# A change to a kernel

A Trainium2 kernel in Tile. Each change is traced through the code before it is run; then its result is given, and at the end why.

## The inputs

From the reference program:

~~~python
D_MODEL = 1024
BATCH = 1
SEQ = 256
DEPTH = 2
D_CONV = D_MODEL // 2
D_POOL = D_MODEL // 2
CONV_K = 31
POOL_WINDOWS = (2, 4, 8, 16)
N_POOL_GROUPS = len(POOL_WINDOWS)
POOL_GROUP = D_POOL // N_POOL_GROUPS
POOL_OUT_GROUP = D_MODEL // N_POOL_GROUPS
N_BRANCHES = 2
D_IN = 2 * D_CONV + D_POOL + N_BRANCHES * D_MODEL
N_EXPERT_GROUPS = 4
EXPERTS_PER_GROUP = 8
N_EXPERTS = N_EXPERT_GROUPS * EXPERTS_PER_GROUP
TOP_K = 2
D_EXPERT = D_MODEL // 4
N_MOD = 6
EPS = 1e-6
kernel_name = "hybrid_conformer_pool_hmoe_adaln"
_drawn_inputs = setup_inputs
def setup_inputs(seed: int = 0) -> dict:
    key = jax.random.key(seed)
    ks = jax.random.split(key, 24)
    f32 = jnp.float32
    nrm = lambda k, shape, scale: (jax.random.normal(k, shape, f32) * scale)
    return {
        "x": nrm(ks[0], (BATCH, SEQ, D_MODEL), 1.0),
        "c": nrm(ks[1], (BATCH, D_MODEL), 1.0),
        "mixer_norm_g": 1.0 + nrm(ks[2], (DEPTH, D_MODEL), 0.05),
        "w_ada": nrm(ks[3], (DEPTH, D_MODEL, N_MOD * D_MODEL), 0.5 * D_MODEL ** -0.5),
        "b_ada": nrm(ks[4], (DEPTH, N_MOD * D_MODEL), 0.02),
        "w_in": nrm(ks[5], (DEPTH, D_MODEL, D_IN), D_MODEL ** -0.5),
        "conv_w": nrm(ks[6], (DEPTH, CONV_K, D_CONV), CONV_K ** -0.5),
        "conv_b": nrm(ks[7], (DEPTH, D_CONV), 0.02),
        "conv_ln_g": 1.0 + nrm(ks[8], (DEPTH, D_CONV), 0.05),
        "conv_ln_b": nrm(ks[9], (DEPTH, D_CONV), 0.02),
        "w_conv_out": nrm(ks[10], (DEPTH, D_CONV, D_MODEL), D_CONV ** -0.5),
        "b_conv_out": nrm(ks[11], (DEPTH, D_MODEL), 0.02),
        "pool_w": nrm(ks[12], (DEPTH, N_POOL_GROUPS, POOL_GROUP, POOL_OUT_GROUP), POOL_GROUP ** -0.5),
        "pool_scale": 1.0 + nrm(ks[13], (DEPTH, D_MODEL), 0.1),
        "w_out": nrm(ks[14], (DEPTH, D_MODEL, D_MODEL), D_MODEL ** -0.5),
        "ffn_norm_g": 1.0 + nrm(ks[15], (DEPTH, D_MODEL), 0.05),
        "w_router_group": nrm(ks[16], (DEPTH, D_MODEL, N_EXPERT_GROUPS), D_MODEL ** -0.5),
        "b_router_group": nrm(ks[17], (DEPTH, N_EXPERT_GROUPS), 0.01),
        "w_router_expert": nrm(ks[18], (DEPTH, D_MODEL, N_EXPERTS), D_MODEL ** -0.5),
        "b_router_expert": nrm(ks[19], (DEPTH, N_EXPERTS), 0.01),
        "w_expert_gate": nrm(ks[20], (DEPTH, N_EXPERTS, D_MODEL, D_EXPERT), D_MODEL ** -0.5),
        "w_expert_up": nrm(ks[21], (DEPTH, N_EXPERTS, D_MODEL, D_EXPERT), D_MODEL ** -0.5),
        "w_expert_down": nrm(ks[22], (DEPTH, N_EXPERTS, D_EXPERT, D_MODEL), D_EXPERT ** -0.5),
        "final_norm_g": 1.0 + nrm(ks[23], (D_MODEL,), 0.05),
    }
def setup_inputs(seed=0):
    import zlib
    import numpy as np
    out = dict(_drawn_inputs(seed))
    spreads = {}
    factors = {'mixer_norm_g': 2.668,
     'conv_b': 5.169,
     'conv_ln_g': 3.905,
     'conv_ln_b': 7.336,
     'b_conv_out': 6.111,
     'b_router_group': 25.222,
     'b_router_expert': 19.291}
    for name, (base, spread) in spreads.items():
        noise = np.random.default_rng([zlib.crc32(name.encode()), seed]).standard_normal(out[name].shape)
        drawn = base * np.exp(spread * noise) if base else spread * noise
        out[name] = __import__('jax').numpy.asarray(drawn.astype(out[name].dtype))
    for name, factor in factors.items():
        out[name] = (out[name] * factor).astype(out[name].dtype)
    return out
~~~

## The kernel

This version passes the check below. Parts that the changes do not touch are left out, as marked.

~~~python
from contextlib import ExitStack
import concourse.bass as bass
import concourse.tile as tile
from concourse import mybir
from concourse._compat import with_exitstack
F32 = mybir.dt.float32
F32R = mybir.dt.float32r
BF = mybir.dt.bfloat16
I32 = mybir.dt.int32
U32 = mybir.dt.uint32
AF = mybir.ActivationFunctionType
OP = mybir.AluOpType
AX = mybir.AxisListType
E = mybir.EngineType
PSUM = bass.MemoryType.PSUM
P = 128
D = 1024
KC = D // P
SEQ = 256
TT = SEQ // P
DEPTH = 2
DCONV = 512
CONV_K = 31
WINDOWS = (2, 4, 8, 16)
NG = 4
EPG = 8
NE = NG * EPG
DE = 256
EPS = 1e-6
CAP = 64
SPC = 256
NCHUNK = NE * CAP // SPC
RING = 13
NSLOT = RING + 2
RC = 8 + NE
BIG = 3.0e38
TAPS1, TAPS2 = 7, 6
ON_DVE = {0, 2, 4, 6, 8, 30, 32, 34, 36, 38}
@with_exitstack
def trunk(ctx, tc, x, c, mixer_norm_g, w_ada, b_ada, w_in, conv_w, conv_b, conv_ln_g, conv_ln_b,
          w_conv_out, b_conv_out, pool_w, pool_scale, w_out, ffn_norm_g,
          w_router_group, b_router_group, w_router_expert, b_router_expert,
          w_expert_gate, w_expert_up, w_expert_down, final_norm_g, out):
    nc = tc.nc
    cst = ctx.enter_context(tc.tile_pool(name="cst", bufs=1))
    ring = ctx.enter_context(tc.tile_pool(name="ring", bufs=RING))
    work = ctx.enter_context(tc.tile_pool(name="work", bufs=1))
    two = ctx.enter_context(tc.tile_pool(name="two", bufs=2))
    psA = ctx.enter_context(tc.tile_pool(name="psA", bufs=2, space=PSUM))
    psB = ctx.enter_context(tc.tile_pool(name="psB", bufs=2, space=PSUM))
    psT = ctx.enter_context(tc.tile_pool(name="psT", bufs=1, space=PSUM))
    psD = ctx.enter_context(tc.tile_pool(name="psD", bufs=3, space=PSUM))
    def pa(shape):
        return psA.tile(shape, F32, name="pa", tag="pa")
    def pb(shape):
        return psB.tile(shape, F32, name="pb", tag="pb")
    def pt(shape):
        return psT.tile(shape, F32, name="pt", tag="pt")
    def pd(shape):
        return psD.tile(shape, F32, name="pd", tag="pd")
    stream = []
    order = {}
    ordinal = []
    tiles = {}
    small = []
    extra = {}
    state = {"issued": 0, "done": -1, "mixers": -1}
    def plan(key, src, shape, slot=None):
        order[key] = len(stream)
        ordinal.append((ordinal[-1] if ordinal else 0) + (slot is None))
        stream.append((key, src, shape, slot))
    def trickle():
        if small:
            dst, src = small.pop(0)
            nc.sync.dma_start(out=dst, in_=src)
    def fits(i):
        key, _, _, slot = stream[i]
        if slot is None:
            return ordinal[i] - (ordinal[state["done"]] if state["done"] >= 0 else 0) <= RING
        return extra.get(slot, -1) <= state["done"] and state["mixers"] >= key[1]
    def issue():
        while state["issued"] < len(stream) and fits(state["issued"]):
            key, src, (a, b), slot = stream[state["issued"]]
            if slot is None:
                t = ring.tile([P, 2048], F32, name="wt", tag="wt")
            else:
                t = work.tile([P, 2048], F32, name="wx", tag=slot)
                extra[slot] = state["issued"]
            v = t[:, :a * b].rearrange("p (a b) -> p a b", b=b)
            nc.sync.dma_start(out=v, in_=src)
            tiles[key] = v
            state["issued"] += 1
            trickle()
    def need(*keys):
        return [tiles[k] for k in keys]
    def done(key):
        state["done"] = max(state["done"], order[key])
        issue()
    def plan_ada(l, m):
        v = w_ada[l].rearrange("(p k) n -> p k n", k=KC)
        for i in range(4):
            plan(("ada", l, m, i), v[:, 2 * i:2 * i + 2, m * D:(m + 1) * D], (2, D))
    def plan_in(l, g):
        v = w_in[l].rearrange("(p k) n -> p k n", k=KC)
        for i in range(2):
            if g < 2:
                c = g * 512 + i * 256
                yield ("in", l, g, i), v[:, :, c:c + 256], (KC, 256)
            else:
                yield ("in", l, g, i), v[:, 4 * i:4 * i + 4, g * 512:(g + 1) * 512], (4, 512)
    def plan_out(l):
        for nm, w, n in (("co", w_conv_out, 2), ("wo", w_out, 4)):
            v = w[l].rearrange("(j p) n -> p j n", p=P)
            for i in range(n):
                plan((nm, l, i), v[:, 2 * i:2 * i + 2, :], (2, D))
    def plan_pair(l, e):
        ents = []
        for nm, w in (("eg", w_expert_gate), ("eu", w_expert_up)):
            for j in range(2):
                ents.append(((nm, l, e + j), w[l, e + j].rearrange("(p k) h -> p k h", k=KC), (KC, DE)))
        for j in range(2):
            ents.append((("ed", l, e + j), w_expert_down[l, e + j].rearrange("(j p) n -> p j n", p=P), (2, D)))
        for i, (key, src, shape) in enumerate(ents):
            q = 3 * e + i
            slot = {RING: "X0", RING + 1: "wh"}.get(q % NSLOT) if q < 3 * NE - NSLOT else None
            plan(key, src, shape, slot)
    groups = [1, 0, 2, 5, 6, 3, 4]
    pre = {0: [(0, 0), (0, 1)], 1: []}
    fill = {0: {1: [(0, 2)]}, 1: {0: [(1, 2)]}}
    in_seq = {}
    late = {l: [(l, 3), (l, 4)] for l in range(DEPTH)}
    post = {0: [(0, 5), (1, 0), (1, 1)], 1: [(1, 5)]}
    for l in range(DEPTH):
        for a in pre[l]:
            plan_ada(*a)
        ents = [e for g in groups for e in plan_in(l, g)]
        ents[1], ents[2] = ents[2], ents[1]
        in_seq[l] = [e[0] for e in ents]
        for n, e in enumerate(ents):
            plan(*e)
            for a in fill[l].get(n, []):
                plan_ada(*a)
            if n == 12:
                plan(("pw", l), pool_w[l].rearrange("g c o -> c g o"), (4, 256))
        for a in late[l]:
            plan_ada(*a)
        plan_out(l)
        for a in post[l]:
            plan_ada(*a)
        for e in range(0, NE, 2):
            plan_pair(l, e)
    cT = cst.tile([P, KC], F32, name="cT")
    nc.scalar.dma_start(out=cT, in_=c[0].rearrange("(p k) -> p k", k=KC))
    xs = cst.tile([P, TT, D], F32, name="xs")
    for tt in range(TT):
        nc.scalar.dma_start(out=xs[:, tt, :], in_=x[0, tt * P:(tt + 1) * P, :])
    ident = cst.tile([P, P], F32, name="ident")
    ones = cst.tile([P, P], F32, name="ones")
    tri = cst.tile([P, P], BF, name="tri")
    onesb = cst.tile([P, P], BF, name="onesb")
    Q = cst.tile([P, 2, P], F32, name="Q")
    jmp = work.tile([P, P], I32, name="jmp", tag="xn")
    nc.gpsimd.iota(jmp, pattern=[[1, P]], base=0, channel_multiplier=-1)
    nc.vector.tensor_scalar(ident, jmp, 0.0, None, op0=OP.is_equal)
    nc.vector.tensor_scalar(tri, jmp, 0.0, None, op0=OP.is_gt)
    nc.vector.memset(ones, 1.0)
    nc.vector.memset(onesb, 1.0)
    nc.vector.memset(Q, 0.0)
    for j in range(4):
        nc.vector.memset(Q[32 * j:32 * j + 1, j // 2, :], 1.0)
    io32c = cst.tile([P, NE], F32, name="io32c")
    iog = cst.tile([P, NG, EPG], F32, name="iog")
    eb = cst.tile([P, NE], BF, name="eb")
    io32 = cst.tile([P, NE], F32, name="io32")
    io256 = cst.tile([P, SPC], F32, name="io256")
    ioch = cst.tile([P, NCHUNK], F32, name="ioch")
    for t, n, step in ((io32c, NE, CAP), (io32, NE, 1), (io256, SPC, 1), (ioch, NCHUNK, SPC)):
        nc.gpsimd.iota(t, pattern=[[step, n]], base=CAP if t is io32c else 0, channel_multiplier=0,
                       allow_small_or_imprecise_dtypes=True)
    nc.gpsimd.iota(iog, pattern=[[1, NG], [0, EPG]], base=0, channel_multiplier=0,
                   allow_small_or_imprecise_dtypes=True)
    nc.vector.tensor_scalar(eb, io32, float(CAP) / P, None, op0=OP.mult)
    mhalf = cst.tile([P, 2], F32, name="mhalf")
    nc.vector.memset(mhalf, -0.5)
    deps = cst.tile([P, 1], F32, name="deps")
    nc.vector.memset(deps, EPS)
    rc16 = cst.tile([P, 4, 16], F32, name="rc16")
    io16 = cst.tile([P, 16], F32, name="io16")
    nc.gpsimd.iota(io16, pattern=[[1, 16]], base=1, channel_multiplier=0,
                   allow_small_or_imprecise_dtypes=True)
    for gi, w in enumerate(WINDOWS):
        nc.vector.tensor_scalar(rc16[:, gi, :], io16, float(w), None, op0=OP.min)
    nc.vector.reciprocal(rc16, rc16)
    cact = cst.tile([P, KC], F32, name="cact")
    cb = cst.tile([P, KC, 32], F32, name="cb")
    nc.scalar.activation(cact, cT, AF.Silu)
    nc.vector.tensor_copy(cb, cact[:, :, None].to_broadcast([P, KC, 32]))
    L = [{} for _ in range(DEPTH)]
    def small_ada(l):
        s = L[l]
        s["bcol"] = cst.tile([P, 6, KC], F32, name=f"bcol{l}")
        small.append((s["bcol"], b_ada[l].rearrange("(m p k) -> p m k", p=P, k=KC)))
        for nm, v in (("mg", mixer_norm_g), ("fg", ffn_norm_g)):
            s[nm] = cst.tile([P, KC], F32, name=f"{nm}{l}")
            small.append((s[nm], v[l].rearrange("(p k) -> p k", k=KC)))
        for nm in ("A1", "B1", "A2", "B2"):
            s[nm] = cst.tile([P, KC], F32, name=f"{nm}{l}")
    def small_mix(l):
        s = L[l]
        rt = work.tile([P, 2 * P + D], F32, name="rows", tag="hT")
        rows = rt[:, :2 * P].rearrange("p (a c) -> p a c", c=P)
        nc.gpsimd.memset(rows, 0.0)
        s["brow"] = rt[:, 2 * P:]
        for z in (0, 64):
            small.append((s["brow"][z:z + 1, :], b_ada[l:l + 1, 2 * D:3 * D]))
        small.append((rows[:124, 0, :], conv_w[l].rearrange("k (j c) -> (k j) c", c=P)))
        o = 0
        for v in (conv_b, conv_ln_g, conv_ln_b, b_conv_out, pool_scale):
            n = v.shape[1] // P
            small.append((rows[o:o + n, 1, :], v[l].rearrange("(j c) -> j c", c=P)))
            o += n
        s["wr"] = wr = work.tile([P, KC, RC], F32, name="wr")
        nc.gpsimd.memset(wr, 0.0)
        small.append((wr[:, :, :NG], w_router_group[l].rearrange("(p k) g -> p k g", k=KC)))
        small.append((wr[:, :, EPG:], w_router_expert[l].rearrange("(p k) g -> p k g", k=KC)))
        s["br"] = work.tile([P, RC], F32, name="br")
        nc.gpsimd.memset(s["br"], -BIG)
        small.append((s["br"][:, :NG], b_router_group[l:l + 1, :].to_broadcast([P, NG])))
        small.append((s["br"][:, EPG:], b_router_expert[l:l + 1, :].to_broadcast([P, NE])))
        s["rows"] = rows
    def vec_cols(l):
        s = L[l]
        p = pt([P, 2, P])
        for i in range(2):
            nc.tensor.transpose(p[:, i, :], s["rows"][:, i, :], ident)
        col = work.tile([P, 152], F32, name="cols")
        nc.vector.tensor_copy(col[:, :124], p[:, 0, :124])
        nc.vector.tensor_copy(col[:, 124:], p[:, 1, :28])
        s["cw"] = col[:, :124].rearrange("p (k j) -> p k j", j=4)
        s["cb"], s["lg"], s["lb"] = (col[:, i:i + 4] for i in (124, 128, 132))
        s["bo"], s["ps"] = (col[:, i:i + 8] for i in (136, 144))
    def halves(v, h):
        return v.rearrange("p (m k) -> p m k", k=KC)[:, :, 4 * h:4 * h + 4]
    pending = []
    def flush(keep=None):
        held = []
        while pending:
            m, f = pending.pop(0)
            if m == keep:
                held.append((m, f))
            else:
                f()
        pending.extend(held)
    def ada(l, m):
        ada_mm(l, m)
        flush()
    def ada_mm(l, m):
        for _ in ada_gen(l, m):
            pass
    def ada_gen(l, m):
        s = L[l]
        row = m in (2, 5)
        ps = pd([P, 512])
        for i in range(4):
            w, = need(("ada", l, m, i))
            for a in range(2):
                for h in range(2):
                    j = 64 * h + 32 * a
                    nc.tensor.matmul(ps[j:j + 32, :], cb[:, 2 * i + a, :], halves(w[:, a, :], h),
                                     start=i == 0, stop=i == 3)
                    yield
            done(("ada", l, m, i))
        part = two.tile([P, 512], F32, name="part", bufs=3)
        nc.scalar.copy(part, ps)
        if row:
            pv = part.rearrange("p (m k) -> p m k", k=4)
            for h in range(2):
                r = slice(64 * h, 64 * h + 1)
                nc.gpsimd.tensor_tensor(pv[r], pv[r], halves(s["brow"][r], h), op=OP.add)
        def fin():
            if row:
                s["g1" if m == 2 else "g2"] = g = work.tile([P, D], F32, name="gb")
                for h in range(2):
                    p = pd([P, 512])
                    nc.tensor.matmul(p, Q[:, h, :], part, start=True, stop=True)
                    nc.scalar.copy(halves(g, h), p)
                return
            p = pt([P, 4, P])
            pk = part.rearrange("p (m k) -> p k m", k=4)
            for k in range(4):
                nc.tensor.transpose(p[:, k, :], pk[:, k, :], ident)
            nm = {0: "B1", 1: "A1", 3: "B2", 4: "A2"}[m]
            nc.vector.tensor_reduce(out=s[nm].rearrange("p (h k) -> p k h", h=2),
                                    in_=p[:, :, ::32].rearrange("p k (h a) -> p k h a", h=2), axis=AX.X, op=OP.add)
            nc.vector.tensor_tensor(s[nm], s[nm], s["bcol"][:, m, :], op=OP.add)
            if nm[0] == "A":
                nc.vector.scalar_tensor_tensor(s[nm], s[nm], 1.0, s["mg" if nm == "A1" else "fg"],
                                               op0=OP.add, op1=OP.mult)
        pending.append((m, fin))
    def square(tt, h, dst, ss):
        hs = slice(h * 512, (h + 1) * 512)
        nc.scalar.activation(dst[:, hs], xs[:, tt, hs], AF.Square, scale=float(D) ** -0.5, accum_out=ss[:, h:h + 1])
    def rms_scale(tt, dst, ss=None):
        if ss is None:
            ss = two.tile([P, 2], F32, name="ss")
            for h in range(2):
                square(tt, h, dst, ss)
        sm = two.tile([P, 1], F32, name="sm")
        nc.vector.scalar_tensor_tensor(sm, ss[:, 0:1], ss[:, 1:2], deps, op0=OP.add, op1=OP.add)
        rs = two.tile([P, 1], F32, name="rs", bufs=4)
        nc.gpsimd.tensor_tensor(rs, sm, mhalf[:, :1], op=OP.pow)
        return rs
    def rms(tt, dst):
        nc.vector.tensor_scalar(dst, xs[:, tt, :], rms_scale(tt, dst), None, op0=OP.mult)
    def transposes(tt, xn, hT, A, B):
        v = xn[:, tt, :].rearrange("p (m k) -> p k m", k=KC)
        for h in range(2):
            p = (pa if h == 0 else pb)([P, 4, P])
            for kk in range(4):
                nc.tensor.transpose(p[:, kk, :], v[:, 4 * h + kk, :], ident)
# ... lines 321 to 328 left out
    def mm3(o, ah, al, bh, bl, start, stop):
        nc.tensor.matmul(o, ah, bh, start=start, stop=False, skip_group_check=True)
        nc.tensor.matmul(o, ah, bl, start=False, stop=False, skip_group_check=True)
        nc.tensor.matmul(o, al, bh, start=False, stop=stop, skip_group_check=True)
    def mixer(l, mix):
        s = L[l]
        xn = work.tile([P, TT, D], F32, name="xn")
        hT = work.tile([P, 2, KC, SEQ], F32R, name="hhl", tag="big")
        for tt in range(TT):
            rms(tt, xn[:, tt, :])
        for h in range(2):
            ft = (mix, work)[h].tile([P, TT, 4, P], F32, name="hf", tag=("acc", "t1")[h])
            for tt in range(TT):
                v = xn[:, tt, :].rearrange("p (m k) -> p k m", k=KC)
                ts = slice(tt * P, (tt + 1) * P)
                p = (pa if h == 0 else pb)([P, 4, P])
                f = ft[:, tt]
                for kk in range(4):
# ... lines 347 to 353 left out
                        nc.vector.tensor_scalar(f[:, kk, :], p[:, kk, :], s["A1"][:, k:k + 1], s["B1"][:, k:k + 1],
                                                op0=OP.mult, op1=OP.add)
# ... lines 356 to 358 left out
        vpad = work.tile([P, 4, 30 + SEQ], F32, name="vpad")
        upad = work.tile([P, 4, 16 + SEQ], F32, name="upad", tag="gb")
        nc.gpsimd.memset(vpad[:, :, :30], 0.0)
        nc.gpsimd.memset(upad[:, :, :16], 0.0)
        sg = work.tile([P, 4, SEQ], F32, name="sg", tag="t1")
        acc = mix.tile([P, 4, SEQ], F32, name="acc")
        st = {}
        seq = in_seq[l] + [("co", l, i) for i in range(2)] + [("wo", l, i) for i in range(4)]
        bufs = [tuple(work.tile([P, 2, 1024], F32R, name=nm, tag=tag) for nm, tag in pair)
                for pair in ((("whi0", "xn"), ("wlo0", "wl0")), (("whi1", "wh"), ("wlo1", "wl1")))]
        sp = {}
        def do_split(n, hf):
            if n >= len(seq):
                return
            w = tiles[seq[n]]
            b = w.shape[2] // 2
            hi, lo = sp[n, hf] = [t[:, hf, :].rearrange("p (a b) -> p a b", b=b) for t in bufs[n % 2]]
            wv = w[:, :, hf * b:(hf + 1) * b]
            nc.scalar.copy(hi, wv)
            eng = nc.vector if 2 * n + hf in ON_DVE else nc.gpsimd
            eng.tensor_tensor(lo, wv, hi.bitcast(F32), op=OP.subtract)
            if hf:
                done(seq[n])
        def mms(n, hf):
            hi, lo = sp.pop((n, hf))
            if n < 4:
# ... lines 385 to 417 left out
        def conv(q):
            c = 0 if q < 4 else min(TAPS1 * (q - 4), 26) if q < 8 else 26 + TAPS2 * (q - 8)
            d = 0 if q < 4 else min(TAPS1 * (q - 3), 26) if q < 8 else 26 + TAPS2 * (q - 7)
            for t, j in taps[c:26 if q == 7 else d]:
                src = vpad[:, j, t:t + SEQ]
                w = s["cw"][:, t, j:j + 1]
                if t == 0:
                    nc.vector.tensor_scalar(acc[:, j, :], src, w, s["cb"][:, j:j + 1], op0=OP.mult, op1=OP.add)
                else:
                    nc.vector.scalar_tensor_tensor(acc[:, j, :], src, w, acc[:, j, :], op0=OP.mult, op1=OP.add)
        n16 = 16 + SEQ
        def pw_of(i):
            return st["pw"][:, 3:7] if i % 2 else st["pw"][:, 0:4]
        def pool_sum(i):
            if i == 0:
                st["pw"] = work.tile([P, 7, n16], F32, name="pw", tag="hT")
            prev = pw_of(i - 1) if i else upad
            d = 1 << i
            lo = (1, 3, 7, 16)[i]
            nc.gpsimd.tensor_tensor(pw_of(i)[:, i:, lo:], prev[:, i:, lo:], prev[:, i:, lo - d:n16 - d], op=OP.add)
        def pool_mean(i):
            if i == 0:
                st["pooled"] = work.tile([P, 4, SEQ], F32, name="pooled", tag="t1")
            cur = pw_of(i)
            nc.vector.scalar_tensor_tensor(st["pooled"][:, i, 16:], cur[:, i, 32:], 1.0 / WINDOWS[i], upad[:, i, 32:],
                                           op0=OP.mult, op1=OP.subtract)
            f = two.tile([P, 16], F32, name="f16")
            nc.vector.tensor_tensor(f, cur[:, i, 16:32], rc16[:, i, :], op=OP.mult)
            nc.vector.tensor_tensor(st["pooled"][:, i, :16], f, upad[:, i, 16:32], op=OP.subtract)
        def pool_out(m2):
            pw = tiles["pw", l]
            p = pd([P, 2, SEQ])
            for q in range(2):
                nc.tensor.matmul(p[:, q, :], pw[:, m2, q * P:(q + 1) * P], st["pooled"][:, m2, :],
                                 start=True, stop=True)
            for q in range(2):
                m = 2 * m2 + q
                nc.vector.scalar_tensor_tensor(st["mixed"][:, m, :], p[:, q, :], s["ps"][:, m:m + 1],
                                               st["mixed"][:, m, :], op0=OP.mult, op1=OP.mult)
        def ln_a():
            pm = pd([P, SEQ])
            for j in range(4):
                nc.tensor.matmul(pm, ones, acc[:, j, :], start=j == 0, stop=j == 3)
            nc.vector.scalar_tensor_tensor(acc, pm[:, None, :].to_broadcast([P, 4, SEQ]), -1.0 / DCONV, acc,
                                           op0=OP.mult, op1=OP.add)
            sq = work.tile([P, 4, SEQ], F32, name="sq", tag="vpad")
            nc.scalar.activation(sq, acc, AF.Square)
            st["sq"] = sq
        def ln_b():
            pv = pt([P, TT])
            for tt in range(TT):
                for j in range(4):
                    nc.tensor.matmul(pv[:, tt:tt + 1], st["sq"][:, j, tt * P:(tt + 1) * P], ones[:, :1],
                                     start=j == 0, stop=j == 3)
            ve = two.tile([P, TT], F32, name="ve")
            nc.vector.tensor_scalar(ve, pv, 1.0 / DCONV, EPS, op0=OP.mult, op1=OP.add)
            rs = two.tile([P, TT], F32, name="rs2")
            nc.gpsimd.tensor_tensor(rs, ve, mhalf, op=OP.pow)
            rb = work.tile([P, TT, P], F32, name="rb", tag="vpad")
            for tt in range(TT):
                nc.vector.tensor_scalar(rb[:, tt, :], ones, rs[:, tt:tt + 1], None, op0=OP.mult)
            st["rb"] = rb
        def ln_c():
            pr = pd([P, SEQ])
            for tt in range(TT):
                nc.tensor.matmul(pr[:, tt * P:(tt + 1) * P], st["rb"][:, tt, :], ident, start=True, stop=True)
            nc.vector.tensor_tensor(acc, acc, pr[:, None, :].to_broadcast([P, 4, SEQ]), op=OP.mult)
            ah = work.tile([P, 4, SEQ], F32R, name="ah", tag="vpad")
            al = work.tile([P, 4, SEQ], F32R, name="al", tag="t1")
            for j in range(4):
                nc.scalar.activation(acc[:, j, :], acc[:, j, :], AF.Silu, bias=s["lb"][:, j:j + 1],
                                     scale=s["lg"][:, j:j + 1])
                nc.scalar.copy(ah[:, j, :], acc[:, j, :])
                nc.vector.tensor_tensor(al[:, j, :], acc[:, j, :], ah[:, j, :].bitcast(F32), op=OP.subtract)
            st["ah"], st["al"] = ah, al
        with tc.manual_schedule(engines={E.PE, E.DVE, E.Activation, E.Pool}):
            for n in range(2):
                for hf in range(2):
                    do_split(n, hf)
            for n in range(14):
                if n == 6:
                    st["mixed"] = work.tile([P, 8, SEQ], F32, name="mixed", tag="X0")
                if n == 10:
                    st["ga"] = work.tile([P, 8, SEQ], F32, name="ga", tag="hT")
                for hf in range(2):
                    mms(n, hf)
                    if n == 0 and hf == 1:
                        vec_cols(l)
                    if n == 11:
                        for m2 in (2 * hf, 2 * hf + 1):
                            pool_out(m2)
                        if hf:
                            done(("pw", l))
                    if n == 13:
                        (ln_b, ln_c)[hf]()
                    conv(2 * n + hf)
                    if hf == 0 and 7 <= n <= 10:
                        pool_mean(n - 7)
                    do_split(n + 2, hf)
                    if hf == 0 and 6 <= n <= 9:
                        pool_sum(n - 6)
                if n == 12:
                    ln_a()
                evac(n)
                if n % 2:
                    flush(2 if n < 11 else None)
                for a in fill[l].get(n, []):
                    ada_mm(*a)
                if n == 7 and l + 1 < DEPTH:
                    small_ada(l + 1)
            for a in late[l]:
                ada_mm(*a)
            mhl = work.tile([P, 2, 8, SEQ], F32R, name="mhl", tag="big")
            ah, al = st["ah"], st["al"]
            cps = [(pa if q % 2 == 0 else pb)([P, 2, SEQ]) for q in range(4)]
            mt4 = mix.tile([P, 4, SEQ], F32, name="mt4", tag="acc")
            def mixed(m2):
                for q in (2 * m2, 2 * m2 + 1):
                    t = mt4[:, q % 4, :]
                    nc.vector.scalar_tensor_tensor(t, cps[q // 2][:, q % 2, :], s["bo"][:, q:q + 1], st["ga"][:, q, :],
                                                   op0=OP.add, op1=OP.mult)
                    nc.gpsimd.tensor_tensor(t, st["mixed"][:, q, :], t, op=OP.add)
                for q in (2 * m2, 2 * m2 + 1):
                    t = mt4[:, q % 4, :]
                    nc.scalar.copy(mhl[:, 0, q, :], t)
                    nc.vector.tensor_tensor(mhl[:, 1, q, :], t, mhl[:, 0, q, :].bitcast(F32), op=OP.subtract)
            for i in range(2):
                for m in range(8):
                    hi, lo = sp[14 + i, m // 4]
                    ms = slice(m % 4 * P, (m % 4 + 1) * P)
                    for jj in range(2):
                        j = 2 * i + jj
                        mm3(cps[m // 2][:, m % 2, :], hi[:, jj, ms], lo[:, jj, ms], ah[:, j, :], al[:, j, :],
                            j == 0 and m % 2 == 0, j == 3)
                    if i == 1 and m in (1, 4):
                        mixed(m // 2 if m == 1 else 1)
                    if m % 4 == 3:
                        do_split(16 + i, m // 4)
                if i == 0:
                    flush()
            ps = [[pd([P, 512]), pd([P, 512])], [pd([P, 512]), pt([P, 512])]]
            def out_mm(i, tt, hs=range(2)):
                ts = slice(tt * P, (tt + 1) * P)
                for h in hs:
                    hi, lo = sp[16 + i, h]
                    for mm in range(2):
                        m = 2 * i + mm
                        mm3(ps[tt][h], mhl[:, 0, m, ts], mhl[:, 1, m, ts], hi[:, mm, :], lo[:, mm, :], m == 0, m == 7)
            def out_add(tt, hs=range(2)):
                for h in hs:
                    hs = slice(h * 512, (h + 1) * 512)
                    t = two.tile([P, 512], F32, name="ot", tag="part", bufs=3)
                    nc.vector.tensor_tensor(t, ps[tt][h], s["g1"][:, hs], op=OP.mult)
                    nc.vector.tensor_tensor(xs[:, tt, hs], xs[:, tt, hs], t, op=OP.add)
            for i in range(2):
                mixed(i + 2)
                for tt in range(TT):
                    out_mm(i, tt)
                    if tt == 1:
                        do_split(18 + i, 0)
                        do_split(18 + i, 1)
            router_prep(l)
        return out_mm, out_add
    def router_prep(l):
        s = L[l]
        b2 = work.tile([P, KC, RC], F32, name="b2", tag="t1")
        nc.vector.tensor_tensor(b2, s["wr"], s["B2"][:, :, None].to_broadcast([P, KC, RC]), op=OP.mult)
        b2s = two.tile([P, RC], F32, name="b2s", bufs=1)
        nc.vector.tensor_reduce(out=b2s, in_=b2.rearrange("p k e -> p e k"), axis=AX.X, op=OP.add)
        p = pd([P, RC])
        nc.tensor.matmul(p, ones, b2s, start=True, stop=True)
        s["lb2"] = work.tile([P, RC], F32, name="lb2")
        nc.vector.tensor_tensor(s["lb2"], p, s["br"], op=OP.add)
        nc.vector.tensor_tensor(s["wr"], s["wr"], s["A2"][:, :, None].to_broadcast([P, KC, RC]), op=OP.mult)
    def route(l, moe, out_mm, out_add):
        s = L[l]
        xT = work.tile([P, KC, SEQ], F32, name="xT", tag="hT")
        xhl = work.tile([P, 2, TT, D], F32R, name="xhl", tag="big")
        scr = work.tile([P, TT, D], F32, name="scr", tag="xn")
        rtile = work.tile([P, 4 * (30 + SEQ)], F32, name="rtile", tag="vpad")
        rtop = [0]
        def rt(name, shape, dt=F32):
            n = 1
            for d in shape[1:]:
                n *= d
            w = n // 2 if dt == BF else n
            v = rtile[:, rtop[0]:rtop[0] + w]
            rtop[0] += w
            if dt != F32:
                v = v.bitcast(dt)
            return v.rearrange(*{2: ("p a -> p a",), 3: ("p (a b) -> p a b",), 4: ("p (a b c) -> p a b c",)}[len(shape)],
                               **dict(zip("abc"[:len(shape) - 2], shape[1:-1])))
        lg = rt("lg", [P, TT, RC])
        gm = rt("gm", [P, TT, 8])
# ... lines 612 to 618 left out
        O = rt("O", [P, TT, 2, NE])
# ... lines 620 to 623 left out
        slot = rt("slot", [P, TT, 2])
        G2 = work.tile([P, 2, TT, SPC], F32R, name="G2", tag="t1")
        rss = []
        rp = []
        gens = [ada_gen(*a) for a in post[l]]
        def fill(n):
            while n and gens:
                if next(gens[0], 0) == 0:
                    gens.pop(0)
                else:
                    n -= 1
        sss = [two.tile([P, 2], F32, name="ss") for _ in range(TT)]
        tps, rps = {}, {}
        def trans(tt):
            v = xs[:, tt, :].rearrange("p (m k) -> p k m", k=KC)
            tps[tt] = [pa([P, 4, P]), pb([P, 4, P])]
            for h in range(2):
                for kk in range(4):
                    nc.tensor.transpose(tps[tt][h][:, kk, :], v[:, 4 * h + kk, :], ident)
        def evac(tt):
            ts = slice(tt * P, (tt + 1) * P)
            nc.scalar.copy(xT[:, :4, ts], tps[tt][0])
            nc.vector.tensor_copy(xT[:, 4:, ts], tps[tt][1])
        def xn_hi(tt, a):
            if a:
                nc.scalar.copy(xhl[:, 0, tt, :], scr[:, tt, :])
            else:
                nc.scalar.activation(scr[:, tt, :], xs[:, tt, :], AF.Identity, scale=rss[tt])
        def xn_lo(tt, h):
            hs = slice(h * 512, (h + 1) * 512)
            nc.gpsimd.tensor_tensor(xhl[:, 1, tt, hs], scr[:, tt, hs], xhl[:, 0, tt, hs].bitcast(F32), op=OP.subtract)
        def router(tt):
            p = rps[tt] = pa([P, RC])
            for k in range(KC):
                nc.tensor.matmul(p, xT[:, k, tt * P:(tt + 1) * P], s["wr"][:, k, :], start=k == 0, stop=k == KC - 1)
        def topk_a(tt):
            p = rps[tt]
            nc.vector.scalar_tensor_tensor(lg[:, tt, :], p, rss[tt], s["lb2"], op0=OP.mult, op1=OP.add)
            nc.vector.max(out=gm[:, tt, :], in_=lg[:, tt, :EPG])
            nc.vector.max_index(out=gx[:, tt, :], in_max=gm[:, tt, :], in_values=lg[:, tt, :EPG])
            nc.vector.tensor_copy(gi[:, tt:tt + 1], gx[:, tt, 0:1])
            nc.vector.tensor_scalar(pen[:, tt, :], iog.rearrange("p g e -> p (g e)"), gi[:, tt:tt + 1], -BIG,
                                    op0=OP.not_equal, op1=OP.mult)
        def topk_b(tt):
            nc.vector.tensor_tensor(lm[:, tt, :], lg[:, tt, EPG:], pen[:, tt, :], op=OP.add)
            nc.vector.max(out=em[:, tt, :], in_=lm[:, tt, :])
            nc.vector.max_index(out=ex[:, tt, :], in_max=em[:, tt, :], in_values=lm[:, tt, :])
            nc.vector.tensor_copy(ei[:, tt, :], ex[:, tt, 0:2])
            nc.vector.tensor_tensor(O[:, tt], io32[:, None, :].to_broadcast([P, 2, NE]),
                                    ei[:, tt, :, None].to_broadcast([P, 2, NE]), op=OP.is_equal)
            nc.vector.tensor_tensor(O12[:, tt, :], O[:, tt, 0], O[:, tt, 1], op=OP.add)
        def count(tt):
            rp.append(pb([P, NE]))
            nc.tensor.matmul(rp[tt], onesb, eb, start=True, stop=False)
            for t2 in range(tt):
                nc.tensor.matmul(rp[tt], onesb, O12[:, t2, :], start=False, stop=False)
            nc.tensor.matmul(rp[tt], tri, O12[:, tt, :], start=False, stop=True)
        def place(tt):
            nc.vector.tensor_tensor(ov[:, tt, :], rp[tt], io32c, op=OP.is_ge)
            nc.vector.scalar_tensor_tensor(px[:, tt, :], ov[:, tt, :], 4096.0, rp[tt], op0=OP.mult, op1=OP.add)
            nc.vector.tensor_tensor(po[:, tt], O[:, tt], px[:, tt, None, :].to_broadcast([P, 2, NE]), op=OP.mult)
            nc.vector.tensor_reduce(out=slot[:, tt, :], in_=po[:, tt], axis=AX.X, op=OP.add)
            onehot(G2[:, 0], tt, slot[:, tt, :])
# ... lines 687 to 705 left out
        s["brow"] = work.tile([P, D], F32, name="brow", tag="wl1")
# ... lines 707 to 734 left out
    def onehot(G, tt, sl):
        nc.vector.tensor_scalar(G[:, tt, :], io256, sl[:, 0:1], None, op0=OP.is_equal)
        nc.vector.scalar_tensor_tensor(G[:, tt, :], io256, sl[:, 1:2], G[:, tt, :].bitcast(F32),
                                       op0=OP.is_equal, op1=OP.add)
# ... lines 739 to 754 left out
        nc.vector.tensor_tensor(slc, r["slot"][:, :, :, None].to_broadcast([P, TT, 2, NCHUNK]),
                                ioch[:, None, None, :].to_broadcast([P, TT, 2, NCHUNK]), op=OP.subtract)
# ... lines 757 to 767 left out
        wt = rt("wt", [P, TT, 2])
        nc.vector.tensor_tensor(wt, pe, dn.to_broadcast([P, TT, 2]), op=OP.mult)
# ... lines 770 to 777 left out
        for tt in range(TT):
# ... lines 779 to 784 left out
    def overflow(l, r, moe):
# ... lines 786 to 788 left out
        with tc.If(flag > 0):
            xn = work.tile([P, TT, D], F32, name="xo", tag="wl1")
            hT = work.tile([P, KC, SEQ], F32, name="hT")
# ... lines 792 to 795 left out
            for e in range(NE):
                ps = [pb([P, 2, DE]) for _ in range(TT)]
                for i, wsrc in enumerate((w_expert_gate, w_expert_up)):
                    w = work.tile([P, KC, DE], F32, name="wgu", tag="wl1")
# ... lines 800 to 804 left out
                wd = work.tile([P, 2, D], F32, name="wd", tag="wl1")
                nc.gpsimd.dma_start(out=wd, in_=w_expert_down[l, e].rearrange("(j p) n -> p j n", p=P))
                for tt in range(TT):
                    p = ps[tt]
                    sl = moe.tile([P, DE], F32, name="sl")
# ... lines 810 to 816 left out
                    aT = moe.tile([P, 2, P], F32, name="aT")
                    nc.vector.tensor_copy(aT, q)
                    for n in range(2):
# ... lines 820 to 823 left out
                        t = two.tile([P, 512], F32, name="ot", tag="part", bufs=3)
                        nc.vector.tensor_tensor(t, o, s["g2"][:, ns], op=OP.mult)
                        nc.vector.tensor_tensor(xs[:, tt, ns], xs[:, tt, ns], t, op=OP.add)
    def experts(l, r, moe):
# ... lines 828 to 831 left out
        def chunk(ch):
            if ch < NCHUNK:
                Gs[ch] = r["G2"][:, ch % 2]
                XTs[ch] = work.tile([P, KC, SPC], F32, name="XT", tag=f"wl{ch % 2}")
                for tt in range(TT):
                    if ch:
                        onehot(Gs[ch], tt, r["slc"][:, tt, :, ch])
# ... lines 839 to 856 left out
                    nc.vector.tensor_scalar(XTs[ch][:, k, :], p[:, kk, :], s["A2"][:, k:k + 1], s["B2"][:, k:k + 1],
                                            op0=OP.mult, op1=OP.add)
        def prep_a(b):
            if b >= nb:
                return
            G, so = Gs[b // 2], (b % 2) * P
            q = pt([P, TT, P])
            for tt in range(TT):
                nc.tensor.transpose(q[:, tt, :], G[:, tt, so:so + P].bitcast(F32), ident)
            GTs[b] = moe.tile([P, TT, P], F32R, name="GT", bufs=2)
            nc.vector.tensor_copy(GTs[b], q)
        def prep_b(b):
            if b >= nb:
                return
            G, so = Gs[b // 2], (b % 2) * P
            w = pt([P, 1])
            for tt in range(TT):
                for j in range(2):
                    nc.tensor.matmul(w[64 * j:64 * j + 64, :], G[:, tt, so + 64 * j:so + 64 * j + 64].bitcast(F32),
                                     r["comb"][:, tt, 2 * b + j:2 * b + j + 1], start=tt == 0, stop=tt == TT - 1)
            wss[b] = moe.tile([P, 1], F32, name="ws", bufs=2)
            nc.vector.tensor_copy(wss[b], w)
        def scatter(b, part):
            if b < 0:
                return
            h, tt = divmod(part, 2)
            hs = slice(h * 512, (h + 1) * 512)
            o = pd([P, 512])
            nc.tensor.matmul(o, GTs[b][:, tt, :], ys[b][0][:, hs], start=True, stop=False)
            nc.tensor.matmul(o, GTs[b][:, tt, :], ys[b][1][:, hs], start=False, stop=True)
            nc.vector.tensor_tensor(xs[:, tt, hs], xs[:, tt, hs], o, op=OP.add)
        def down(b, n):
            wd = need(*(("ed", l, 2 * b + j) for j in range(2)))
            ns = slice(n * 512, (n + 1) * 512)
            o = pd([P, 512])
            for h in range(2):
                for j in range(2):
                    nc.tensor.matmul(o[64 * j:64 * j + 64, :], aTs[b][:, h, 64 * j:64 * j + 64], wd[j][:, h, ns],
                                     start=h == 0, stop=h == 1)
            yh, yl = ys[b]
            y = two.tile([P, 512], F32, name="y", tag="part", bufs=3)
            nc.vector.tensor_tensor(y, o, s["g2"][:, ns], op=OP.mult)
            nc.scalar.copy(yh[:, ns], y)
            nc.vector.tensor_tensor(yl[:, ns], y, yh[:, ns].bitcast(F32), op=OP.subtract)
        aTs = {}
        def blocks():
          with tc.manual_schedule(engines={E.PE}):
            for b in range(nb):
# ... lines 905 to 910 left out
                XT = XTs[b // 2]
                for i, nm in enumerate(("eg", "eu")):
                    w = need(*((nm, l, 2 * b + j) for j in range(2)))
                    for k in range(KC):
                        for j in range(2):
                            nc.tensor.matmul(p[64 * j:64 * j + 64, i, :], XT[:, k, so + 64 * j:so + 64 * j + 64],
                                             w[j][:, k, :], start=k == 0, stop=k == KC - 1)
                    done((nm, l, 2 * b + 1))
                    if b == 0:
                        if nm == "eg":
                            prep_b(0)
                        else:
                            r["fill"](100)
                            flush()
                            prep_a(0)
                sl = moe.tile([P, DE], F32, name="sl", bufs=1)
# ... lines 927 to 930 left out
                scatter(b - 1, 1)
                q = pt([P, 2, P])
                for h in range(2):
                    nc.tensor.transpose(q[:, h, :], sl[:, h * P:(h + 1) * P], ident)
                aTs[b] = moe.tile([P, 2, P], F32, name="aT", bufs=1)
# ... lines 936 to 939 left out
                prep_a(b + 1)
                yhl = work.tile([P, 2, D], F32R, name="yhl", tag="xn")
                ys[b] = (yhl[:, 0, :], yhl[:, 1, :])
                down(b, 0)
                prep_b(b + 1)
                down(b, 1)
                done(("ed", l, 2 * b + 1))
                if b == 5 and l + 1 < DEPTH:
                    small_mix(l + 1)
                if l + 1 == DEPTH and b in (5, 9):
                    final_gain(b)
            for part in range(4):
                scatter(nb - 1, part)
        chunk(0)
        for kp in range(4):
            gather(0, kp)
        weights(l, r)
        return blocks
    fin_g = {}
    def final_gain(b):
        if b == 5:
            fz = work.tile([P, 2, D], F32, name="fz", tag="hT")
            fin_g["row"], fin_g["b"] = fz[:, 0, :], fz[:, 1, :]
            nc.gpsimd.memset(fin_g["row"], 0.0)
            nc.scalar.dma_start(out=fin_g["row"][0:1, :], in_=final_norm_g.rearrange("(a n) -> a n", a=1))
        else:
            for h in range(2):
                p = pd([P, 512])
                nc.tensor.matmul(p, Q[:, 0, :], fin_g["row"][:, h * 512:(h + 1) * 512], start=True, stop=True)
                nc.scalar.copy(fin_g["b"][:, h * 512:(h + 1) * 512], p)
    small_ada(0)
    small_mix(0)
    issue()
    for l in range(DEPTH):
        for a in pre[l]:
            ada(*a)
        with tc.tile_pool(name=f"mix{l}", bufs=1) as mix:
            outs = mixer(l, mix)
        with tc.tile_pool(name=f"moe{l}", bufs=1) as moe:
# ... lines 979 to 982 left out
    xn = work.tile([P, TT, D], F32, name="xn")
    for tt in range(TT):
        rs = rms_scale(tt, xn[:, tt, :])
        for h in range(2):
            hs = slice(h * 512, (h + 1) * 512)
            nc.vector.scalar_tensor_tensor(xn[:, tt, hs], xs[:, tt, hs], rs, fin_g["b"][:, hs], op0=OP.mult, op1=OP.mult)
            nc.sync.dma_start(out=out[0, tt * P:(tt + 1) * P, hs], in_=xn[:, tt, hs])
_INS = ['x', 'c', 'mixer_norm_g', 'w_ada', 'b_ada', 'w_in', 'conv_w', 'conv_b', 'conv_ln_g', 'conv_ln_b',
# ... lines 991 to 993 left out
_OUTS = [((1, SEQ, D), 'float32')]
def kernel(**inputs):
# ... lines 996 to 1000 left out
    for name in _INS:
        a = _np.ascontiguousarray(inputs[name])
        arrays[f"in_{name}_dram"] = a
        args.append(nc.dram_tensor(f"in_{name}_dram", a.shape, mybir.dt.from_np(a.dtype), kind="ExternalInput").ap())
    for i, (shape, dtype) in enumerate(_OUTS):
        dt = mybir.dt.from_np(_np.dtype(dtype))
        args.append(nc.dram_tensor(f"out_{i}_dram", shape, dt, kind="ExternalOutput").ap())
# ... lines 1008 to 1012 left out
~~~

## The check

Each version is built for the chip and then run in the instruction-level simulator with its race detector on. The run must end, and the outputs must be finite and agree with the reference within bounds. A version can fail by a data race, a semaphore race, a deadlock, NaN or inf, wrong values, a read of memory that it has not written, or a refusal by the build. The simulator fills memory that was never written with NaN and refuses most reads of bytes that still belong to an earlier tile. Tile gives a tile its slot at its first write; tiles of one tag take their slots in the order in which the code first writes them, while other ready work may be reordered; a deadlock over slots is found when the kernel is built.

## Change 1, to the kernel above

~~~diff
--- before.py
+++ after.py
@@ -34,6 +34,8 @@
 NSLOT = RING + 2
 RC = 8 + NE
 BIG = 3.0e38
+LF = (4, 3, 3, 2)
+CF = (2, 2, 0, 0, 3, 3, 3, 3)
 TAPS1, TAPS2 = 7, 6
 ON_DVE = {0, 2, 4, 6, 8, 30, 32, 34, 36, 38}
 @with_exitstack
@@ -93,8 +95,11 @@
             trickle()
     def need(*keys):
         return [tiles[k] for k in keys]
+    finished = set()
     def done(key):
-        state["done"] = max(state["done"], order[key])
+        finished.add(key)
+        while state["done"] + 1 < len(stream) and stream[state["done"] + 1][0] in finished:
+            state["done"] += 1
         issue()
     def plan_ada(l, m):
         v = w_ada[l].rearrange("(p k) n -> p k n", k=KC)
@@ -112,7 +117,7 @@
         for nm, w, n in (("co", w_conv_out, 2), ("wo", w_out, 4)):
             v = w[l].rearrange("(j p) n -> p j n", p=P)
             for i in range(n):
-                plan((nm, l, i), v[:, 2 * i:2 * i + 2, :], (2, D))
+                yield (nm, l, i), v[:, 2 * i:2 * i + 2, :], (2, D)
     def plan_pair(l, e):
         ents = []
         for nm, w in (("eg", w_expert_gate), ("eu", w_expert_up)):
@@ -128,7 +133,7 @@
     pre = {0: [(0, 0), (0, 1)], 1: []}
     fill = {0: {1: [(0, 2)]}, 1: {0: [(1, 2)]}}
     in_seq = {}
-    late = {l: [(l, 3), (l, 4)] for l in range(DEPTH)}
+    late = {l: {("co", l, 0): [(l, 3)], ("co", l, 1): [(l, 4)]} for l in range(DEPTH)}
     post = {0: [(0, 5), (1, 0), (1, 1)], 1: [(1, 5)]}
     for l in range(DEPTH):
         for a in pre[l]:
@@ -142,9 +147,10 @@
                 plan_ada(*a)
             if n == 12:
                 plan(("pw", l), pool_w[l].rearrange("g c o -> c g o"), (4, 256))
-        for a in late[l]:
-            plan_ada(*a)
-        plan_out(l)
+        for e in plan_out(l):
+            plan(*e)
+            for a in late[l].get(e[0], []):
+                plan_ada(*a)
         for a in post[l]:
             plan_ada(*a)
         for e in range(0, NE, 2):
@@ -293,6 +299,41 @@
             nc.vector.tensor_reduce(out=s[nm].rearrange("p (h k) -> p k h", h=2),
                                     in_=p[:, :, ::32].rearrange("p k (h a) -> p k h a", h=2), axis=AX.X, op=OP.add)
             nc.vector.tensor_tensor(s[nm], s[nm], s["bcol"][:, m, :], op=OP.add)
+            if nm[0] == "A":
+                nc.vector.scalar_tensor_tensor(s[nm], s[nm], 1.0, s["mg" if nm == "A1" else "fg"],
+                                               op0=OP.add, op1=OP.mult)
+        pending.append((m, fin))
+    def ada_dve(l, m):
+        s = L[l]
+        row = m in (2, 5)
+        acc = [two.tile([P, 512], F32, name="part", bufs=3).rearrange("p (m k) -> p m k", k=4) for _ in range(2)]
+        for i in range(4):
+            w, = need(("ada", l, m, i))
+            for a in range(2):
+                k = 2 * i + a
+                for h in range(2):
+                    src = halves(w[:, a, :], h)
+                    if k == 0:
+                        nc.vector.tensor_scalar(acc[h], src, cact[:, k:k + 1], None, op0=OP.mult)
+                    else:
+                        nc.vector.scalar_tensor_tensor(acc[h], src, cact[:, k:k + 1], acc[h], op0=OP.mult, op1=OP.add)
+                    yield
+            done(("ada", l, m, i))
+        def fin():
+            if row:
+                s["g1" if m == 2 else "g2"] = g = work.tile([P, D], F32, name="gb")
+                for h in range(2):
+                    r = slice(64 * h, 64 * h + 1)
+                    nc.gpsimd.tensor_tensor(acc[h][r], acc[h][r], halves(s["brow"][r], h), op=OP.add)
+                    p = pd([P, 512])
+                    nc.tensor.matmul(p, ones, acc[h].rearrange("p m k -> p (m k)"), start=True, stop=True)
+                    nc.scalar.copy(halves(g, h), p)
+                return
+            p = pt([P, KC])
+            for k in range(KC):
+                nc.tensor.matmul(p[:, k:k + 1], acc[k // 4][:, :, k % 4], ones[:, :1], start=True, stop=True)
+            nm = {0: "B1", 1: "A1", 3: "B2", 4: "A2"}[m]
+            nc.vector.tensor_tensor(s[nm], p, s["bcol"][:, m, :], op=OP.add)
             if nm[0] == "A":
                 nc.vector.scalar_tensor_tensor(s[nm], s[nm], 1.0, s["mg" if nm == "A1" else "fg"],
                                                op0=OP.add, op1=OP.mult)
@@ -490,6 +531,13 @@
                 nc.scalar.copy(ah[:, j, :], acc[:, j, :])
                 nc.vector.tensor_tensor(al[:, j, :], acc[:, j, :], ah[:, j, :].bitcast(F32), op=OP.subtract)
             st["ah"], st["al"] = ah, al
+        gens = [ada_dve(*a) for v in late[l].values() for a in v]
+        def step(n):
+            while n and gens:
+                if next(gens[0], 0) == 0:
+                    gens.pop(0)
+                else:
+                    n -= 1
         with tc.manual_schedule(engines={E.PE, E.DVE, E.Activation, E.Pool}):
             for n in range(2):
                 for hf in range(2):
@@ -514,6 +562,8 @@
                     if hf == 0 and 7 <= n <= 10:
                         pool_mean(n - 7)
                     do_split(n + 2, hf)
+                    if n > 11:
+                        step(LF[2 * n - 24 + hf])
                     if hf == 0 and 6 <= n <= 9:
                         pool_sum(n - 6)
                 if n == 12:
@@ -525,8 +575,6 @@
                     ada_mm(*a)
                 if n == 7 and l + 1 < DEPTH:
                     small_ada(l + 1)
-            for a in late[l]:
-                ada_mm(*a)
             mhl = work.tile([P, 2, 8, SEQ], F32R, name="mhl", tag="big")
             ah, al = st["ah"], st["al"]
             cps = [(pa if q % 2 == 0 else pb)([P, 2, SEQ]) for q in range(4)]
@@ -553,6 +601,8 @@
                         mixed(m // 2 if m == 1 else 1)
                     if m % 4 == 3:
                         do_split(16 + i, m // 4)
+                    if m % 2:
+                        step(CF[4 * i + m // 2])
                 if i == 0:
                     flush()
             ps = [[pd([P, 512]), pd([P, 512])], [pd([P, 512]), pt([P, 512])]]
@@ -573,6 +623,10 @@
                 mixed(i + 2)
                 for tt in range(TT):
                     out_mm(i, tt)
+                    if i == 0:
+                        step((2, 100)[tt])
+                    elif tt == 0:
+                        flush()
                     if tt == 1:
                         do_split(18 + i, 0)
                         do_split(18 + i, 1)
@@ -915,7 +969,8 @@
                         for j in range(2):
                             nc.tensor.matmul(p[64 * j:64 * j + 64, i, :], XT[:, k, so + 64 * j:so + 64 * j + 64],
                                              w[j][:, k, :], start=k == 0, stop=k == KC - 1)
-                    done((nm, l, 2 * b + 1))
+                    for j in range(2):
+                        done((nm, l, 2 * b + j))
                     if b == 0:
                         if nm == "eg":
                             prep_b(0)
@@ -943,7 +998,8 @@
                 down(b, 0)
                 prep_b(b + 1)
                 down(b, 1)
-                done(("ed", l, 2 * b + 1))
+                for j in range(2):
+                    done(("ed", l, 2 * b + j))
                 if b == 5 and l + 1 < DEPTH:
                     small_mix(l + 1)
                 if l + 1 == DEPTH and b in (5, 9):
~~~

### Trace

1. The hunks, in order.
 - Constants `LF`, `CF`: step counts only.
 - `done`: `state["done"]` becomes the end of a contiguous finished prefix. This touches the issue of tag `wt` and of the extra slots.
 - `plan_out` becomes a generator. `late` becomes a dict, so the stream is co0, ada3 x4, co1, ada4 x4, wo0..3.
 - `ada_dve`: a generator with two `part` tiles from `two` (bufs=3), DVE accumulation over weights, and a deferred `fin` using `pt` or `pd`.
 - `gens`/`step` in `mixer`, with calls at n=12,13, in the conv-out loop and in the w_out loop. The `ada_mm` loop over `late` is removed.
 - A new `flush()` at i=1, tt=0 of the w_out loop.
 - `done` is called for both experts of a pair.

2. Do the weights exist in `tiles` when `need(("ada", l, 3, 0))` first runs? The first `step` comes at n=12, hf=0, after `do_split(14, 0)`. At n=11, hf=1 `done(("pw", l))` runs, and then `do_split(13, 1)` calls `done(seq[13])`. The prefix therefore reaches in13, provided every earlier entry was marked: the inputs are marked by `do_split`, the (l,2) or (1,2) entries by `ada_gen`, and pw at n=11. `fits` allows 13 further ordinals: co0, ada3 x4, co1, ada4 x4, wo0, wo1, wo2. All are issued, so no key is missing. wo3 needs the prefix at co0, which `do_split(14, 1)` supplies. `do_split(18, ...)` reads wo2 and `do_split(19, ...)` reads wo3, both issued by then. This lookup closes.

3. Does the prefix rule strand an entry? The expert keys for even experts were formerly never marked, and the two loops `for j in range(2)` now mark both. Experts cover b=0..15, hence e=0..31. The post ada entries are marked inside `ada_gen`, which `r["fill"](100)` drains at b=0. The stream advances.

4. Operands of `ada_dve`. `src = halves(w[:, a, :], h)` is [P,128,4] SBUF F32, and `acc[h]` is the same shape. `cact[:, k:k + 1]` is a [P,1] F32 scalar, written at set-up. For vectors, `fin` runs eight matmuls with a [P,128] stationary view and `ones[:, :1]` into separate columns of `p`. Output row m' of column k is the sum over partitions of element (m', k%4) of half k//4, matching `bcol[:, m, :]`, whose layout is (p k). Each matmul starts and stops on its own, so clearing the bank's written bits destroys no open sum. The values and operands are sound. The `row` arm is not reached with m=3,4.

5. Count the yields. `yield` stands inside the `h` loop: 4 x 2 x 2 = 16 per generator. It yields None, and None == 0 is false, so each such call subtracts one from n. The code after the last yield, `done(("ada", l, m, 3))` and `pending.append((m, fin))`, needs a 17th call, which returns the default 0, pops the generator and subtracts nothing.
 - n=12: 4 and 3, total 7.
 - n=13: 3 and 2, total 12.
 - Conv-out i=0: m=1 gives 2, m=3 gives 2, total 16. At m=5 and m=7 `step(0)` does not enter the loop.
 So when `if i == 0: flush()` runs, generator 3 is suspended at its 16th yield and its `fin` is not in `pending`. That flush emits nothing for m=3.

6. What does i=1, m=1 do? `mixed(0)` is emitted, then `step(3)`. The first `next` finishes generator 3 and appends its `fin`. The following ones run generator 4:
 - call 1: its two tiles are created, and DVE writes `acc[0]` (k=0, h=0);
 - call 2: DVE writes `acc[1]` (k=0, h=1);
 - call 3: k=1, h=0.
 The next flush in the code is `elif tt == 0: flush()` in the w_out loop at i=1.

7. Does tag `part` have a slot for that second write? The tiles come from `two.tile([P, 512], F32, name="part", bufs=3)`, so three slots exist. The earlier (l,2) tile was given up by the flush at n=11. Live tiles in order are: generator 3 `acc[0]` in slot 0, generator 3 `acc[1]` in slot 1, generator 4 `acc[0]` in slot 2. Generator 4 `acc[1]` is the fourth. Generator 3's tiles are read last by the matmuls of its `fin`, four on `acc[0]` and four on `acc[1]`, so neither slot 0 nor slot 1 can be released before those PE instructions. The fourth write must wait for `fin` of m=3.

8. Can `fin` run before that DVE write? The section is under `tc.manual_schedule(engines={E.PE, E.DVE, E.Activation, E.Pool})`, so the written order is the order of these engines.
 - PE, in order: the rest of conv-out i=1, `out_mm(0, 0)`, `out_mm(0, 1)`, `out_mm(1, 0)`, and only then the eight matmuls of `fin` for m=3.
 - `out_mm(1, 0)` reads `mhl[:, 0, m, ts]` and `mhl[:, 1, m, ts]` for m=2,3.
 - Those are written by `mixed(1)`: Activation's `nc.scalar.copy` and DVE's subtract, fed by DVE's `scalar_tensor_tensor`.
 - `mixed(1)` is emitted at i=1, m=4, after the m=1 step, so on DVE it stands behind the blocked write of generator 4's `acc[1]`.
 The circle is: DVE write of `acc[1]` (m=4) -> slot of generator 3 -> PE matmuls of `fin` -> `out_mm(1, 0)` in PE order -> `mhl` 2,3 -> `mixed(1)` on DVE -> the blocked DVE write. It is closed.

9. Does anything open it? More slots would, but `bufs=3` is explicit. If `out_add`'s `tag="part"` were a separate tag, four tiles of `ada_dve` would still compete for three slots. A flush between generator 3's end and generator 4's `acc[1]` write would, but the last one before that write runs while `pending` has no m=3 entry. Reordering would, but DVE and PE are both in the manual set. The left-out lines of `mms`, `evac` and `route` hold no flush inside this stretch, since at i=0 and i=1 of conv-out all calls are printed: `mm3`, `mixed`, `do_split`, `step`. The circle remains, in layer 0 already.

10. Other places, briefly. The `pt` tile of `fin` in bank tag `pt` (bufs=1) would precede or follow `ps[1][1] = pt([P, 512])`. That w_out tile is first written at `out_mm(0, 1)`, and its last reader is `out_add`, returned to `route` and run after the mixer. A `fin` flushed at i=1, tt=0 allocates `pt` again while that tile is still being accumulated, and `out_mm(1, 1)` and `out_add` come later in PE and DVE order. With one slot this is a second circle of the same kind: `fin`'s matmuls wait for the release of `ps[1][1]`, whose later matmuls stand behind them on PE. Its finding has the same class.

11. Weighing. Arithmetic, weight issue order and operands hold. Two slot circles exist: `part` with four live tiles in three slots, met first and on every schedule, and `pt` with a single slot asked for while `ps[1][1]` is open. Both are fixed by engine order, so the scheduler should find the cycle when the kernel is built. The forecast is a deadlock over slots, before any value is computed.

Verdict before the run: it deadlocks (chance of passing: 4 in 100).

### Result

The version deadlocked.

~~~text
DeadlockException: Deadlock detected!
Tile wr_5404 (needed by I-5405, InstMemset from kernel.py::229) is waiting for a slot of tag 'wr' (without tag= or offset=, a tile's tag is its name) of pool 'work' (bufs=1); all of that tag's slots are held by wr_137.
Tile br_5406 (needed by I-5407, InstMemset from kernel.py::233) is waiting for a slot of tag 'br' (without tag= or offset=, a tile's tag is its name) of pool 'work' (bufs=1); all of that tag's slots are held by br_139.
Tile part_1495 (needed by I-1497, InstTensorScalarPtr from kernel.py::317) is waiting for a slot of tag 'part' (without tag= or offset=, a tile's tag is its name) of pool 'two' (bufs=3); all of that tag's slots are held by part_1264, part_1265, part_1494.
Tile wt_1540 (needed by I-1541, InstDMACopy from kernel.py::92) is waiting for a slot of tag 'wt' (without tag= or offset=, a tile's tag is its name) of pool 'ring' (bufs=13); all of that tag's slots are held by wt_1058, wt_1213, wt_1223, wt_1296, wt_1298, wt_1354, wt_1424, wt_1490, wt_1492, wt_1514, wt_832, wt_904, wt_986.
Tile wx_2062 (needed by I-2063, InstDMACopy from kernel.py::92) is waiting for a slot of tag 'X0' of pool 'work' (bufs=1); all of that tag's slots are held by mixed_763.
Tile wx_2064 (needed by I-2065, InstDMACopy from kernel.py::92) is waiting for a slot of tag 'wh' of pool 'work' (bufs=1); all of that tag's slots are held by whi1_326.
If the tiles on a line above must be live at the same time, raise bufs= for their tag or give some of them another tag.
  line 1064, in kernel: with tile.TileContext(nc) as tc:
~~~

## Trying a fix

Steps 7 and 8 found it: part_1495, written at I-1497, is generator 4's second accumulator; part_1264 and part_1265 are generator 3's, part_1494 generator 4's first. The repair needs an earlier `fin` for m=3, and another PSUM tag for m=4 because of step 10's circle.

~~~diff
--- before.py
+++ after.py
@@ -330,5 +330,5 @@
                     nc.scalar.copy(halves(g, h), p)
                 return
-            p = pt([P, KC])
+            p = pa([P, KC])
             for k in range(KC):
                 nc.tensor.matmul(p[:, k:k + 1], acc[k // 4][:, :, k % 4], ones[:, :1], start=True, stop=True)
@@ -537,4 +537,6 @@
                 if next(gens[0], 0) == 0:
                     gens.pop(0)
+                    if gens:
+                        flush()
                 else:
                     n -= 1
~~~

The m=3 matmuls now precede generator 4's writes, so two `part` slots come free. `mixed(0)` has already read `cps[0]`, which leaves a `pa` slot; by the m=4 flush all of `cps` has been read. `bufs` and space totals stay. The remaining risk is a later slot fault in left-out lines of `route`, or a wait on weights now issued by finished prefix; both look less likely than a pass. Chance of passing: 85 in 100.

The patched version passed the check.

The run confirms that the patched version builds and agrees with the reference; it was not run on a chip. The patch cures the fault. DVE now waits at generator 4's start for the m=3 matmuls. "needs an earlier `fin`" is too strong: four `part` slots would also meet that shortage, space permitting. The move to `pa` was not tested alone. The unused `row` arm takes `pd`, whose three slots `ps` then holds.

## Why change 1 failed

A slot comes free only after the last use of its tile, and under `manual_schedule` that use must not stand, in PE and DVE order, behind the write that waits for the slot. The rule comes from the code: three `part` slots, one `pt` slot and a written order on both engines.

Before the change, `ada_mm` ran each late generator to its end with one `part` tile each, so two tiles were live in three slots. `if i == 0: flush()` then emitted both `fin` bodies, with `pt` taken before `ps[1][1]` was first written.

On a chip. The build stops while the instructions are being ordered, so no program exists and nothing reaches a chip.

The trace in hindsight. The forecast was right. Steps 5 to 8 decided it and hold: 16 calls against 17 needed, then the fourth `part` tile, then the PE and DVE order.

The failing run bears out step 9 in that no left-out line released a slot. It does not test step 10, since PE stops before that flush. The patched version does not have the `pt` circle: both late `fin` bodies take `pa`. The m=3 one follows the reads of `cps[0]` by `mixed(0)`, and the m=4 one follows `mixed(3)`, the last reader of `cps`. No run kept `pt` with the first circle gone, so that circle rests on the code alone.

To carry over. When a generator that defers its final consumer is interleaved by fixed step counts, count the calls up to each flush, including the call that runs the code after the last yield. Then count the live tiles of its tag at the next generator's first writes, and check which PSUM tag the deferred consumer takes and whether the last use of the tile that holds its slot stands before it in engine order.
